# A change to a kernel

A Trainium2 kernel in raw Bass. Each change is traced through the code before it is run; then its result is given, and at the end why.

## The inputs

From the reference program:

~~~python
D_MODEL = 1024
BATCH = 1
SEQ = 512
DEPTH = 2
MEM_LEN = 256
Q_BLOCK = 128
NSA_Q_BLOCK = 32
N_BUCKETS = 32
MAX_DISTANCE = 128
RMS_EPS = 1e-6
ROPE_THETA = 10000.0
NEG_INF = -1e30
D_FF = 2816
A_HEADS = 8
A_KV = 2
A_GRP = A_HEADS // A_KV
A_DH = 64
CMP_LEN = 32
CMP_STRIDE = 16
SLC_LEN = 64
SLC_TOP = 16
WIN = 512
FORCE_BONUS = 1e3
B_HEADS = 8
B_DH = 64
IDX_HEADS = 8
IDX_DH = 32
IDX_TOPK_MAX = 256
C_HEADS = 8
C_Q_RANK = 256
C_KV_RANK = 128
C_DN = 64
C_DR = 32
C_DV = 64
D_HEADS = 4
D_DH = 64
D_DV = 128
X_HEADS = 4
X_DH = 128
N_BIAS_HEADS = A_HEADS + B_HEADS + D_HEADS
EV_SIZES = (A_HEADS * A_DH, 6 * A_KV * A_DH, 3 * A_HEADS,
            B_HEADS * B_DH, B_DH, B_DH, IDX_HEADS * IDX_DH, IDX_DH, IDX_HEADS)
EV_IN = sum(EV_SIZES)
EV_OUT = A_HEADS * A_DH + B_HEADS * B_DH
OD_SIZES = (C_Q_RANK, C_KV_RANK, C_DR, D_HEADS * 2 * D_DH, D_HEADS * 2 * D_DH, D_HEADS * D_DV)
OD_IN = sum(OD_SIZES)
OD_OUT = C_HEADS * C_DV + D_HEADS * D_DV
~~~

The reference program's inputs, by name, type and shape:

~~~text
x: float32 [1, 512, 1024]
mem: float32 [1, 256, 1024]
rel_bias_table: float32 [32, 20]
norm_pre: float32 [2, 4, 1024]
norm_post: float32 [2, 4, 1024]
mem_norm: float32 [2, 1024]
ffn_wg: float32 [2, 2, 1024, 2816]
ffn_wu: float32 [2, 2, 1024, 2816]
ffn_wd: float32 [2, 2, 2816, 1024]
ev_w_in: float32 [1, 1024, 2240]
ev_cmp_pe: float32 [1, 2, 32, 64]
ev_cmp_w: float32 [1, 2, 32, 64, 64]
ev_w_out: float32 [1, 1024, 1024]
od_w_in: float32 [1, 1024, 1952]
od_q_norm: float32 [1, 256]
od_kv_norm: float32 [1, 128]
od_w_uq: float32 [1, 256, 768]
od_w_ukv: float32 [1, 128, 1024]
od_lambda: float32 [1, 4, 64]
od_subln: float32 [1, 128]
od_w_out: float32 [1, 1024, 1024]
xa_wq: float32 [2, 1024, 512]
xa_wkv: float32 [2, 1024, 1024]
xa_wo: float32 [2, 512, 1024]
~~~

## The kernel

This version passes the check below. Parts that the changes do not touch are left out, as marked.

~~~python
import math
import numpy as np
import concourse.bass as bass
from concourse import mybir
F32, F32R, BF16, I32 = mybir.dt.float32, mybir.dt.float32r, mybir.dt.bfloat16, mybir.dt.int32
ACT, ALU = mybir.ActivationFunctionType, mybir.AluOpType
P = 128
D, T, MEM, DFF, DEPTH = 1024, 512, 256, 2816, 2
KC = D // P
NT = T // P
MT = MEM // P
FC = DFF // P
BUCKETS, MAX_DIST = 32, 128
A_HEADS, B_HEADS, C_HEADS, D_HEADS, X_HEADS = 8, 8, 8, 4, 4
BIAS_HEADS = A_HEADS + B_HEADS + D_HEADS
DH, IDX_HEADS, IDX_DH, TOPK = 64, 8, 32, 128
# ... lines 17 to 20 left out
EPS = 1e-6
# ... lines 22 to 24 left out
LINE = T + P - 1
LINE_BYTES = 128
RSQRT_SEED = float(0x5F340000)
NEWTON_A, NEWTON_B, HALLEY = 1.5254416, -0.5250442, 0.375
R = 4
HALF = (slice(0, T // 2), slice(T // 2, T))
# ... lines 31 to 33 left out
N_LOGIT, N_PROB, N_PROBT = 3, 5, 3
IDX_RING = 4
K_ORDER = (0, 2, 1, 3)
SCALE_AT, TURN_AT, OUT_AT = 3, 4, 6
DOWN_TILES = (8, 7, 7)
# ... lines 39 to 44 stand in the diff
def plan():
    units, chunks, u, c = {}, {}, 0, 0
    def add(name, nu, nc_):
        nonlocal u, c
        units[name], chunks[name] = u, c
# ... lines 50 to 80 left out
def build(nc, a):
    UNIT, CHUNK, N_UNITS = plan()
    JOBS = attention_jobs()
# ... lines 84 to 102 left out
    h_hi = keep.put("h_hi", [P, KC, T], F32R)
    h_lo = keep.put("h_lo", [P, KC, T], F32R)
    y_ffn = Region(at_h).put("y_ffn", [P, KC, T], F32)
    r_sb = keep.put("r_tok", [P, T], F32)
# ... lines 107 to 110 left out
    ident = keep.put("ident", [P, P], F32)
# ... lines 112 to 160 left out
    od = m.put("od_proj", [P, OD_IN, T], F32)
    dv = m.put("diff_v", [P, D_HEADS, NT, P], F32)
# ... lines 163 to 199 left out
    lines_dram = nc.dram_tensor("bias_lines", [BIAS_HEADS, LINE + 1], F32, kind="Internal").ap()
    line_rows = nc.dram_tensor("bias_line_rows", [BIAS_HEADS, P, LINE + 1], F32, kind="Internal").ap()
    bank = [nc.alloc_psum_tensor(f"bank{b}", [P, 512], F32) for b in range(8)]
    B_STAT, B_RT = 4, 5
    B_T, B_O = (6, 7), (3, 4)
    B_STEP = (6, 7)
    B_SPARE = 7
    scaled_y = [bank[6][:, h] for h in HALF]
    hi_copy = bank[7][:, HALF[0]].bitcast(F32R)
    r_half = (bank[B_RT][:, HALF[0]], bank[B_STAT][:, HALF[1]])
    def bank_of(name, c, half=0):
# ... lines 211 to 216 stand in the diff
    SQ_SLOTS = [t[:, h] for h in HALF for t in (step[0], step[1], sq[0], sq[1])]
    def sq_slot(i):
        half, c = divmod(i, KC)
# ... lines 220 to 226 stand in the diff
        return sems[name]
    raw_loaded = [sem(f"raw_loaded{j}") for j in range(R)]
    slot_taken = sem("slot_taken")
    hi_split = sem("hi_split")
    split_done = sem("split_done")
    unit_done = sem("unit_done")
    chunk_out = sem("chunk_out")
# ... lines 234 to 237 left out
    sq_done = sem("sq_done")
    sq_added = sem("sq_added")
    pre_added = sem("pre_added")
    stat_done = sem("stat_done")
# ... lines 242 to 250 left out
    lo_done = sem("lo_done")
    dve_done = sem("dve_done")
    turned = sem("turned")
    rows_done = sem("rows_done")
# ... lines 255 to 281 left out
    mla_ready = sem("mla_ready")
# ... lines 283 to 298 left out
    for kind, k in [("pre", 0), ("post", 1), ("pre", 1), ("mem", 0), ("post", 2), ("pre", 2), ("post", 3), ("pre", 3),
                    ("post", 4), ("pre", 4), ("post", 5), ("pre", 5), ("cq", 0), ("ckv", 0), ("sub", 0), ("mem", 1),
                    ("post", 6), ("pre", 6), ("post", 7), ("pre", 7), ("post", 8)]:
# ... lines 302 to 311 left out
    for kind, k in [("post", 1), ("mem", 0), ("post", 2), ("post", 3), ("post", 4), ("post", 5), ("mem", 1), ("post", 6),
                    ("post", 7), ("post", 8)]:
# ... lines 314 to 321 left out
    SPLIT, n_split = {}, 0
# ... lines 323 to 325 left out
        SPLIT[name] = n_split
        n_split += k
    TURN, n_turn = {}, 1
    for name, k in [("vg", 1), ("ev_v", 2), ("xv0", 4), ("dv", 4), ("xv1", 4)]:
        TURN[name] = n_turn
        n_turn += k
    V_ROWS = {"vg": 2, "ev_v": 3, "xv0": 10, "dv": 14, "xv1": 18}
    ev_heads = [h for f in range(A_HEADS // 2) for h in (f, f + 4)] + list(range(A_HEADS, A_HEADS + B_HEADS))
    STRIPS = {0: (ev_heads, ev_strip, [sem(f"ev_strip_in{j}") for j in range(4)], 2),
              2: (list(range(A_HEADS + B_HEADS, BIAS_HEADS)), od_strip, [sem(f"od_strip_in{j}") for j in range(3)], 1)}
    EV_POS = {h: k for k, h in enumerate(ev_heads)}
    def kind_of(job):
        phase, (kind, h, i) = job
# ... lines 339 to 342 left out
        s.update(opens=True, closes=True, turns=True)
# ... lines 344 to 350 left out
        if kind in ("slc", "win"):
# ... lines 352 to 381 left out
    SUB_AT = 5
    BUFS = [ev_bufs, x_bufs, od_bufs, od_bufs, x_bufs]
    INFO = [[kind_of((p, job)) for job in jobs] for p, jobs in enumerate(JOBS)]
    n_turns = 0
    for infos in INFO:
        for n, info in enumerate(infos):
            info["turn"] = n_turns
            n_turns += info["turns"]
            after = infos[n + 1]["out"][0] if n + 1 < len(infos) else None
            info["ends"] = after != info["out"][0]
    def out_rows(phase, f):
# ... lines 393 to 398 stand in the diff
    def strip_group(phase, s, size):
        return max(info["strip"] // size for info in INFO[phase][:s + 1])
    def first_of(phase, s, size):
        group = strip_group(phase, s, size)
# ... lines 403 to 405 left out
    def up_ready(engine, unit, k):
        if k < 3:
            engine.wait_ge(mla_chunk, 3 * unit + k + 1)
        else:
            engine.wait_ge(unit_done, UNIT["uq"] + unit + 1)
# ... lines 411 to 417 left out
    with nc.Block() as block:
        @block.sync
        def _(sp):
            sp.dma_start(ident[:], a["consts"][:, C_ID:C_ID + P]).then_inc(const_in, 16)
            sp.dma_start(gains[:], a["gains"]).then_inc(const_in, 16)
            sp.dma_start(row_ok[:], a["row_ok"]).then_inc(const_in, 16)
            def load(j, src, cols):
                sp.dma_start(raw[j][:, 0:cols], src).then_inc(raw_loaded[j], 16)
            def load_x(c):
                sp.dma_start(x[:, c, :], a["x"][:, c, :]).then_inc(x_in[c], 16)
            def stream(u0, n, source, first=0, cols=KC * P):
                for k in range(first, n):
                    if (n - k) % R == 0:
                        break
                    if u0 + k >= R:
                        sp.wait_ge(split_done, u0 + k - R + 1)
# ... lines 434 to 437 left out
                with sp.Fori(0, loops) as i:
                    for b in range(R):
                        sp.wait_ge(split_done, R * i + u0 + k + b - R + 1)
                        load((u0 + k + b) % R, source(R * i + k + b), cols)
            def ffn(f):
# ... lines 443 to 450 left out
                u0 = UNIT[f"down{f}"]
                with sp.Fori(0, KC // R) as i:
                    for b in range(3 * R):
                        n, part = b // 3, b % 3
                        at, t = P * sum(DOWN_TILES[:part]), P * DOWN_TILES[part]
                        sp.wait_ge(split_done, 3 * R * i + u0 + b - R + 1)
# ... lines 457 to 479 left out
        def _(pool):
# ... lines 481 to 529 left out
            def ffn(s, f):
                projection(f"up{f}", 2 * FC, s)
                u0 = UNIT[f"down{f}"]
# ... lines 533 to 536 left out
            def q_parts(k0, k1):
# ... lines 538 to 540 left out
                for k in range(k0, k1):
                    src, hi, lo = q_head(k)
# ... lines 543 to 613 left out
        def _(pe):
            def product(b, j, tile, hi, lo, first, last, n=T, at=0):
                w, out = slice(P * tile, P * tile + P), bank[b][:, at:at + n]
                pe.matmul(out, w_hi[j][:, w], hi, start=first, stop=False)
                pe.matmul(out, w_hi[j][:, w], lo, start=False, stop=False)
                return pe.matmul(out, w_lo[j][:, w], hi, start=False, stop=last)
            def chunk_of_unit(u, c, j, b, hi, lo, n=T):
                pe.wait_ge(split_done, u + 1)
                pe.wait_ge(chunk_out, c - R + 1)
                for k in range(KC):
                    mm = product(b, j, k, hi[:, k, 0:n], lo[:, k, 0:n], k == 0, k == KC - 1, n)
                mm.then_inc(unit_done, 1)
            def chunks(name, n, first, hi, lo, cols=T):
                u0, c0 = UNIT[name], CHUNK[name]
                for k in range(first, n):
                    if (n - k) % R == 0:
                        break
                    chunk_of_unit(u0 + k, c0 + k, (u0 + k) % R, (c0 + k) % R, hi, lo, cols)
                else:
                    return
                with pe.Fori(0, (n - k) // R) as i:
                    for b in range(R):
                        chunk_of_unit(R * i + u0 + k + b, R * i + c0 + k + b, (u0 + k + b) % R, (c0 + k + b) % R,
                                      hi, lo, cols)
# ... lines 638 to 685 left out
            def pre_norm(s, name):
                key, u0, c0 = ("pre", s), UNIT[name], CHUNK[name]
# ... lines 688 to 718 left out
            def pre_norm_by_halves(s, name):
                key, u0, c0 = ("pre", s), UNIT[name], CHUNK[name]
                for half in range(2):
                    for k in range(R):
                        if half == 0:
                            pe.wait_ge(split_done, u0 + k + 1)
                            pe.wait_ge(chunk_out, c0 + k - R + 1)
                        for c in range(4 * half, 4 * half + 4):
                            pe.wait_ge(lo_done, SPLIT[f"pre{s}"] + c + 1)
                            mm = product((c0 + k) % R, (u0 + k) % R, c, h_hi[:, c, :], h_lo[:, c, :], c == 0, c == KC - 1)
                        if half:
                            mm.then_inc(unit_done, 1)
# ... lines 731 to 735 left out
            def first_pre_norm():
                pe.wait_ge(split_done, 1)
                for c in range(KC):
                    pe.wait_ge(lo_done, c + 1)
                    mm = product(0, 0, c, h_hi[:, c, :], h_lo[:, c, :], c == 0, c == KC - 1)
                mm.then_inc(unit_done, 1)
                for k in range(1, R):
# ... lines 743 to 745 left out
                    pe.wait_ge(split_done, k + 1)
                    for c in range(KC):
                        mm = product(k, k, c, h_hi[:, c, :], h_lo[:, c, :], c == 0, c == KC - 1)
                    mm.then_inc(unit_done, 1)
# ... lines 750 to 752 left out
                pe.wait_ge(rows_done, 2)
                spare_unit("up0")
            def ffn(s, f):
# ... lines 756 to 761 left out
                u0, c0 = UNIT[name], CHUNK[name]
                for n in range(KC - 1):
                    for part, tiles in enumerate(DOWN_TILES):
                        u, k0 = u0 + 3 * n + part, sum(DOWN_TILES[:part])
                        pe.wait_ge(split_done, u + 1)
                        if part == 0:
                            pe.wait_ge(chunk_out, c0 + n - R + 1)
                        if n == 0:
                            pe.wait_ge(act_done, FC * f + k0 + tiles)
# ... lines 771 to 773 left out
                        mm.then_inc(unit_done, 1)
                for half, t in enumerate(HALF):
                    pe.wait_ge(chunk_out, c0 + (KC - 1 if half else KC - R))
                    for part, tiles in enumerate(DOWN_TILES):
                        u, k0 = u0 + 3 * (KC - 1) + part, sum(DOWN_TILES[:part])
                        pe.wait_ge(split_done, u + 1)
                        for k in range(k0, k0 + tiles):
                            mm = product(bank_of(name, KC - 1, half), u % R, k - k0, act_hi[:, k, t], act_lo[:, k, t], k == 0, k == FC - 1,
# ... lines 782 to 784 left out
                            if half == 1 and k == k0 + tiles - 1:
                                mm.then_inc(unit_done, 1)
                            if half == 1 and k == 3:
                                half_sums(s + 1, 0)
                            if half == 1 and k == 12:
                                turn_half(s + 1, 0)
# ... lines 791 to 800 stand in the diff
                probTs = BUFS[phase][2]
                n = len(infos)
                def logit(s):
                    j, info = j0 + s, infos[s]
                    banks = B_S[phase]
                    if s >= len(banks):
# ... lines 807 to 814 stand in the diff
                    if phase == 0 and s in (1, 2, 3, 4):
                        pe.wait_ge(k_lo_pool, 2 * s)
                    if phase == 0 and JOBS[0][s] == ("dsa", 0, 0):
                        pe.wait_ge(k_lo_pool, 9)
                    more = info["mask"] is not None
                    if info["k_lo"] is not None:
# ... lines 821 to 824 left out
                    if info["mask"] is not None:
                        mm = pe.matmul(out, ident_bf[:], info["mask"], start=False, stop=True)
                    mm.then_inc(qk_done, 1)
                def turn(s):
                    j, info = j0 + s, infos[s]
                    if not info["turns"]:
                        return
                    t, prob = info["turn"], probs_of(phase, s)
# ... lines 833 to 838 stand in the diff
                    mm.then_inc(probT_done, 1)
                def output(s):
                    info = infos[s]
                    if not info["turns"]:
                        return
                    t = info["turn"]
                    chunk, features, tokens = info["out"]
                    pe.wait_ge(probT_copied, t + 1)
                    if chunk >= 2 and info["opens"] and tokens.start == 0 and features.start == 0:
                        if phase == 2:
                            pe.wait_ge(sub_sq, chunk - 1)
                        else:
                            pe.wait_ge(lo_done, SPLIT[OUT_KEY[phase]] + chunk - 1)
# ... lines 852 to 866 left out
            def out_projection(name, s, mem):
                u0, c0 = UNIT[name], CHUNK[name]
# ... lines 869 to 876 left out
                def fill(share):
                    if share == 0:
                        pe.wait_ge(lo_done, SPLIT[f"mem{mem}"] + KC)
                    for k in MEM_SHARES[share]:
                        u, c = UNIT[f"xkv{mem}"] + k, CHUNK[f"xkv{mem}"] + k
                        chunk_of_unit(u, c, u % R, c % R, mem_hi, mem_lo, MEM)
                post_norm(s + 1, fill)
                fill(2)
            def even_mixer(s):
                pre_norm(s, "ev_in")
                c0 = CHUNK["ev_in"]
                def half_chunk(c, part):
                    u, b = UNIT["ev_in"] + c, c0 + c
                    if part == 0:
                        pe.wait_ge(split_done, u + 1)
# ... lines 892 to 894 left out
                    if part:
                        mm.then_inc(unit_done, 1)
# ... lines 897 to 908 left out
                pe.wait_ge(rows_done, V_ROWS["vg"] + 1)
# ... lines 910 to 914 left out
                pe.wait_ge(rows_done, V_ROWS["vg"] + 1)
                for k, src in enumerate((VS, VW)):
                    pe.wait_ge(chunk_out, c0 + src + 1)
# ... lines 918 to 925 left out
                pe.wait_ge(rows_done, V_ROWS["ev_v"] + 5)
# ... lines 927 to 931 left out
                pe.wait_ge(rows_done, V_ROWS["ev_v"] + 2 + 5)
                pe.wait_ge(pad_zero, 6)
                attention(0)
                pe.wait_ge(lo_done, SPLIT["ev_o"] + KC)
                out_projection("ev_out", s, 0)
            def cross(s, n):
                pre_norm_by_halves(s, f"xq{n}")
                for h in range(X_HEADS):
                    if h >= 2:
                        pe.wait_ge(rows_done, V_ROWS[f"xv{n}"] + h - 1)
                    pe.wait_ge(chunk_out, CHUNK[f"xkv{n}"] + X_HEADS + h + 1)
                    turn_rows(f"xv{n}", h, xkv[:, X_HEADS + h, :], MT)
                pe.wait_ge(rows_done, V_ROWS[f"xv{n}"] + X_HEADS)
                pe.wait_ge(chunk_out, CHUNK[f"xq{n}"] + X_HEADS)
                attention(1 if n == 0 else 4)
                u0, c0 = UNIT[f"xo{n}"], CHUNK[f"xo{n}"]
                pe.wait_ge(lo_done, SPLIT[f"xo{n}"] + X_HEADS)
                for c in range(R):
                    pe.wait_ge(split_done, u0 + c // 2 + 1)
# ... lines 951 to 954 left out
                    if c % 2:
                        mm.then_inc(unit_done, 1)
                for half, t in enumerate(HALF):
                    for c in range(R, KC):
                        pe.wait_ge(split_done, u0 + c // 2 + 1)
# ... lines 960 to 962 left out
                        for k in range(X_HEADS):
                            mm = product(bank_of(f"xo{n}", c), (u0 + c // 2) % R, X_HEADS * (c % 2) + k, h_hi[:, k, t],
                                         h_lo[:, k, t], k == 0, k == X_HEADS - 1, T // 2, T // 2 * half)
                        mm.then_inc(half_done if half == 0 or c % 2 == 0 else unit_done, 1)
                        if half == 1 and c == R:
                            half_sums(s + 1, 0)
                        if half == 1 and c == R + 2:
                            turn_half(s + 1, 0)
# ... lines 971 to 994 stand in the diff
                        n = NT * h + i
                        mm = pe.matmul(bank[B_STAT][:, n:n + 1], diff_sq[:, h, P * i:P * i + P], ones[:],
                                       start=n == 0, stop=n == NT * D_HEADS - 1, skip_group_check=True)
                mm.then_inc(stat_done, 1)
                uq, ukv, c0 = UNIT["uq"], UNIT["ukv"], CHUNK["uq"]
                jv = ukv % R
                pe.wait_ge(lo_done, SPLIT["ckv"] + 1)
                def up_queries(unit):
                    pe.wait_ge(split_done, uq + unit + 1)
                    for m_ in range(4):
                        for k in range(2):
                            mm = product((c0 + m_) % R, (uq + unit) % R, 2 * m_ + k, cq_hi[:, k, :], cq_lo[:, k, :],
                                         k == 0, k == 1)
                        mm.then_inc(*((mla_chunk, 1) if m_ < 3 else (unit_done, 1)))
                up_queries(0)
                pe.wait_ge(split_done, ukv + 1)
# ... lines 1011 to 1021 left out
                for m_ in range(4):
                    mm = product((c0 + m_) % R, jv, m_, ckv_hi[:], ckv_lo[:], True, True)
                    mm.then_inc(*((mla_chunk, 1) if m_ < 3 else (unit_done, 1)))
                pe.wait_ge(chunk_out, c0 + 12)
                pe.wait_ge(q_nope, 4 + 4 + NT)
                pe.wait_ge(mla_ready, 4)
# ... lines 1028 to 1037 left out
                pe.wait_ge(lo_done, SPLIT["od_o"] + C_HEADS)
                pe.wait_ge(sub_lo, D_HEADS)
# ... lines 1040 to 1054 left out
        def _(act):
            def pre_norm_parts(s):
# ... lines 1057 to 1061 left out
                for c in range(KC):
# ... lines 1063 to 1067 left out
                    act.activation(h_hi[:, c, :], x[:, c, :], ACT.Copy, scale=gains[:, g:g + 1]).then_inc(hi_done, 1)
# ... lines 1069 to 1072 left out
            def pre_norm_halves(s, name, y):
# ... lines 1074 to 1080 left out
                for i in range(2 * KC):
# ... lines 1082 to 1087 left out
                    act.activation(h_hi[:, c, t], x[:, c, t], ACT.Copy, scale=gains[:, g:g + 1]).then_inc(hi_done, 1)
                    square(i)
                pre_norm_r(s)
            def first_half(s, name, y, c):
                src = bank[bank_of(name, c)][:, HALF[0]]
                act.wait_ge(half_done, HALF0[s] + c - HALVED[s][0] + 1)
                act.activation(post_buf(s, c)[:, HALF[0]], src, ACT.Square).then_inc(sq_done, 1)
                act.activation(y[:, c, HALF[0]], src, ACT.Copy).then_inc(half_copied, 1)
            def last_half(s, name, y, c):
                src = bank[bank_of(name, c, 1)][:, HALF[1]]
                if c % 2:
                    act.wait_ge(unit_done, UNIT[name] + (3 * KC if len(HALVED[s]) == 1 else c // 2 + 1))
                else:
                    act.wait_ge(half_done, HALF0[s] + 4 + (c - 4) // 2 + 1)
                act.activation(post_buf(s, c)[:, HALF[1]], src, ACT.Square).then_inc(last_sq if c == KC - 1 else sq_done, 1)
                act.activation(y[:, c, HALF[1]], src, ACT.Copy).then_inc(chunk_out, 1)
            def pre_norm_r(s):
                act.wait_ge(r_turned, SQ["pre", s]["rt"] + 1)
                act.activation(r_sb[:], bank[B_RT][:], ACT.Copy).then_inc(r_copied, 1)
# ... lines 1107 to 1109 left out
            def squares(s, name, y, n0=0, n1=KC):
                key = ("post", s)
                last_unit = UNIT[name] + LAST_UNITS[name.rstrip("0123")]
                for c in range(n0, n1):
                    src = y[:, c, :]
                    if c == KC - 1:
                        act.wait_ge(unit_done, last_unit)
                        src = bank[(CHUNK[name] + c) % R][:]
                    else:
                        act.wait_ge(chunk_out, CHUNK[name] + c + 1)
                    if c >= 3:
                        act.wait_ge(sq_added, ADD[key] + c - 2)
                    act.activation((sq_sum if c == 0 else sq[c % 2])[:], src, ACT.Square).then_inc(sq_done, 1)
# ... lines 1123 to 1133 left out
            def ffn(s, f, before=None):
                if s:
                    pre_norm_halves(s, *before)
                c0 = CHUNK[f"up{f}"]
                with act.Fori(0, FC // 2) as i:
                    for p in range(2):
# ... lines 1140 to 1149 stand in the diff
                act.wait_ge(turned, n + 1)
                src = bank[B_T[n % 2]][:].rearrange("p (i t) -> p i t", i=NT)[:, :, frm:frm + DH]
                return act.activation(dst[:, :, to:to + DH], src, ACT.Copy)
            def load_strip(phase, k):
                heads, bufs, strip_in, _ = STRIPS[phase]
                src = bass.AP(line_rows.tensor, P * (LINE + 1) * heads[k] + P - 1, [[LINE, P], [1, T]])
                act.dma_start(bufs[k % len(bufs)][:], src).then_inc(strip_in[k % len(bufs)], 16)
# ... lines 1157 to 1163 stand in the diff
                    heads, bufs, _, size = STRIPS[phase]
                def exp(s):
                    j, info = j0 + s, infos[s]
                    act.wait_ge(logit_done, j + 1)
# ... lines 1168 to 1172 left out
                    if s >= N_PROB:
                        act.wait_ge(probT_done, infos[s - N_PROB]["turn"] + 1)
                    prob = probs_of(phase, s)
                    for g, (at, w, _, _) in enumerate(info["parts"]):
                        ins = act.activation(prob[:, at:at + w], logits[s % N_LOGIT][:, at:at + w], ACT.Exp, scale=-1.0,
                                             bias=neg_max[:, j % 8, g:g + 1], accum_out=row_sum[:, j % 8, g:g + 1])
                    ins.then_inc(exp_done, 1)
                def copy(s):
# ... lines 1181 to 1188 left out
                    act.activation(probTs[t % N_PROBT][0:info["rows"], 0:w], bank[B_T[t % 2]][0:info["rows"], 0:w],
                                   ACT.Copy).then_inc(probT_copied, 1)
                def output_leaves(s):
                    f = infos[s]["out"][0]
                    act.wait_ge(pv_done, infos[s]["turn"] + 1)
                    src = bank[B_O[f % 2]]
                    if phase == 2:
                        act.activation(diff_o[:, f, :], src[:], ACT.Copy).then_inc(diff_out, 1)
                        act.activation(diff_sq[:, f, :], src[:], ACT.Square).then_inc(sub_sq, 1)
                    else:
# ... lines 1199 to 1204 stand in the diff
                        exp(s)
                    if s > OUT_AT and infos[s - OUT_AT - 1]["ends"]:
                        output_leaves(s - OUT_AT - 1)
                    if s in hooks:
                        hooks[s]()
            def memory(n, split_key):
                act.wait_ge(lo_done, SPLIT[split_key] + KC)
# ... lines 1212 to 1223 left out
            def even_mixer(s):
# ... lines 1225 to 1232 left out
                act.wait_ge(rows_done, V_ROWS["vg"] + 1)
# ... lines 1234 to 1255 left out
                for b in range(2):
                    copy_half("ev_v", b, v_pad[b][0], 0, 0)
                    copy_half("ev_v", b, v_pad[b][1], DH, DH).then_inc(rows_done, 1)
                act.wait_ge(cmp_zero, 3)
                act.wait_ge(cmp_done, 1)
                for g in range(2):
                    act.activation(kc[DH * g:DH * g + DH, GC * g:GC * g + N_CMP], bank[4][0:DH, N_CMP * g:N_CMP * g + N_CMP],
                                   ACT.Copy).then_inc(rows_done, 1)
                act.wait_ge(cmp_done, 2)
                act.activation(vcT[:], bank[5][0:DH, 0:2 * N_CMP], ACT.Copy).then_inc(rows_done, 1)
                act.wait_ge(cmp_done, 3)
                for g in range(2):
                    cols = slice(DH * g, DH * g + DH)
                    act.activation(vc[GC * g:GC * g + N_CMP, cols], bank[4][0:N_CMP, P + DH * g:P + DH * g + DH],
                                   ACT.Copy).then_inc(rows_done, 1)
# ... lines 1271 to 1275 left out
            def cross(s, n):
                pre_norm(s)
                for h in range(X_HEADS):
                    copy_rows(f"xv{n}", h, xv[:, h, :, :], MT)
                attention(1 if n == 0 else 4)
                halved_squares(s + 1, f"xo{n}", x_y)
            def odd_mixer(s):
                pre_norm_halves(s, "down2", y_ffn)
                first_strips(2)
                c0 = CHUNK["od_in"]
                for k in range(2):
                    act.wait_ge(chunk_out, c0 + CQ + k + 1)
                    act.activation(sq[k][:], od[:, CQ + k, :], ACT.Square).then_inc(sq_done, 1)
                act.wait_ge(stat_done, SQ["cq", 0]["stat"] + 1)
                act.activation(sq[0][:], od[:, CKV, :], ACT.Square).then_inc(sq_done, 1)
# ... lines 1291 to 1301 stand in the diff
                b0 = CHUNK["uq"]
                for k in range(4):
                    up_ready(act, 1, k)
                    src = bank[(b0 + k) % R]
                    act.activation(mla_q[0:DN, 2 * k, :], src[0:DN, :], ACT.Copy).then_inc(q_nope, 1)
                    act.activation(mla_q[0:DN, 2 * k + 1, :], src[DN:P, :], ACT.Copy).then_inc(chunk_out, 1)
# ... lines 1308 to 1313 left out
                def sub_high(h):
                    act.wait_ge(sub_normed, h + 1)
                    act.activation(h_hi[:, 4 + h, :], diff_o[:, h, :], ACT.Copy).then_inc(sub_hi, 1)
                attention(3, hooks={SUB_AT * (h + 1) + 2: lambda h=h: sub_high(h) for h in range(D_HEADS)})
                act.wait_ge(sub_lo, D_HEADS)
# ... lines 1319 to 1329 left out
            act.activation(lines[:, 0:512], bank[6][0:BIAS_HEADS, :], ACT.Copy).then_inc(rows_done, 1)
            act.activation(lines[:, 512:LINE + 1], bank[7][0:BIAS_HEADS, 0:LINE + 1 - 512], ACT.Copy).then_inc(rows_done, 1)
            act.wait_ge(rows_done, 2)
# ... lines 1333 to 1336 left out
            act.activation(ident_bf[:], ident[:], ACT.Copy).then_inc(lam_exp, 1)
# ... lines 1338 to 1349 left out
        def _(dve):
            n_small = [0]
            def small(ins):
                n_small[0] += 1
                ins.then_inc(dve_done, 1)
                dve.wait_ge(dve_done, n_small[0])
            rs_at = [0]
            def rsqrt_op(k, d, at=0, w=NT):
# ... lines 1358 to 1362 left out
                if k == 0:
                    ins = dve.tensor_scalar(value, stat, 1.0 / d, EPS, ALU.mult, ALU.add)
                elif k == 1:
                    ins = dve.tensor_scalar(y0.bitcast(I32), value.bitcast(I32), -0.5, RSQRT_SEED, ALU.mult, ALU.add)
                elif k == 2:
                    ins = dve.scalar_tensor_tensor(part, value, HALLEY * NEWTON_B, y0, ALU.mult, ALU.mult)
                elif k == 3:
                    ins = dve.tensor_tensor(t, part, y0, ALU.mult)
                elif k == 4:
                    ins = dve.scalar_tensor_tensor(y1, t, HALLEY * NEWTON_A, y0, ALU.add, ALU.mult)
                elif k == 5:
                    ins = dve.scalar_tensor_tensor(part, value, HALLEY ** -2, y1, ALU.mult, ALU.mult)
                elif k == 6:
                    ins = dve.tensor_tensor(t, part, y1, ALU.mult)
                elif k == 7:
                    ins = dve.tensor_tensor(t_sb, part, y1, ALU.mult)
                elif k == 8:
                    ins = dve.scalar_tensor_tensor(part, t, -10.0 / 3.0, t_sb, ALU.add, ALU.mult)
# ... lines 1381 to 1468 left out
            def leave(name, c, unit, dst, r):
                dve.wait_ge(unit_done, UNIT[name] + unit)
                b = bank_of(name, c)
                dve.tensor_tensor(dst, bank[b][:, 0:r.shape[-1]], r, ALU.mult).then_inc(chunk_out, 1)
# ... lines 1473 to 1495 left out
            def ffn(s, f):
                u0, c0 = UNIT[f"up{f}"], CHUNK[f"up{f}"]
# ... lines 1498 to 1531 left out
            def attention(phase, hooks={}):
# ... lines 1533 to 1536 left out
                def logit(s):
# ... lines 1538 to 1546 left out
                    for g, (at, w, bias, _) in enumerate(info["parts"]):
                        ins = dve.tensor_tensor_reduce(
# ... lines 1549 to 1556 left out
                def scale(s):
# ... lines 1558 to 1566 left out
                    for g, (at, w, _, gate_) in enumerate(info["parts"]):
                        out, r = prob[:, at:at + w], coef[:, j % 8, g:g + 1]
                        if gate_ is None:
                            ins = dve.tensor_scalar(out, out, r, None, ALU.mult)
                        else:
                            ins = dve.tensor_scalar(out, out, r, gate_, ALU.mult, ALU.mult)
# ... lines 1573 to 1589 left out
            def even_mixer(s):
# ... lines 1591 to 1598 left out
                for tile, at_ in ((v_pad[0][0], DH), (v_pad[0][1], 0), (v_pad[1][0], DH), (v_pad[1][1], 0), (v_pad[2][1], 0)):
                    dve.memset(tile[:, :, at_:at_ + DH], 0.0).then_inc(pad_zero, 1)
# ... lines 1601 to 1643 left out
                dve.wait_ge(chunk_out, CHUNK["ev_in"] + EV_IN)
# ... lines 1645 to 1651 left out
            def cross(s, n):
                for h in range(X_HEADS):
                    leave(f"xq{n}", h, h + 1, xq[:, h, :], r_sb[:])
                attention(1 if n == 0 else 4)
                halved_chunks(s + 1, f"xo{n}", x_y, lambda c: c // 2 + 1)
                seam_halves(s + 1, f"xo{n}", x_y)
# ... lines 1658 to 1670 stand in the diff
                                                 ALU.mult, ALU.mult).then_inc(mla_ready, 1)
                    for k, c in enumerate(cs):
# ... lines 1673 to 1679 stand in the diff
                small(dve.tensor_tensor(step[1][e, :], od[0:DR, KR, :], rope_t[0:DR, 0, :], ALU.mult))
                small(dve.tensor_tensor(step[0][e, :], od[DR:2 * DR, KR, :], rope_t[DR:2 * DR, 1, :], ALU.mult))
                dve.tensor_tensor(step[1][e, :], step[1][e, :], step[0][e, :], ALU.add).then_inc(krope_done, 1)
                for k in range(4):
                    up_ready(dve, 0, k)
                    dve.tensor_tensor(rope_x[k][:], bank[(CHUNK["uq"] + k) % R][:], rope_t[:, k % 2, :],
                                      ALU.mult).then_inc(chunk_out, 1)
                dve.wait_ge(chunk_out, CHUNK["uq"] + 4)
# ... lines 1688 to 1691 left out
                dve.tensor_copy(mla_k[e, :, :], step[1][e, :].unsqueeze(1).to_broadcast([DR, C_HEADS, T])).then_inc(mla_ready, 1)
                for k in range(4):
                    up_ready(dve, 2, k)
                    dve.tensor_copy(mla_k[0:DN, 2 * k + 1, :], bank[(CHUNK["uq"] + k) % R][DN:P, :]).then_inc(chunk_out, 1)
# ... lines 1696 to 1704 left out
                hooks = {SUB_AT * (h + 1) + 1: lambda h=h: norm_sub(h) for h in range(D_HEADS)}
# ... lines 1706 to 1764 left out
def tiles(w, kt, cols):
    return w.reshape(kt, P, cols, P).transpose(2, 1, 0, 3).reshape(cols, P, kt * P)
def vectors(g):
    return g.reshape(-1, P).T
def kernel(x, mem, rel_bias_table, norm_pre, norm_post, mem_norm, ffn_wg, ffn_wu, ffn_wd,
# ... lines 1770 to 1774 left out
    ins = {"consts": consts, "onehot": onehot, "row_ok": row_ok}
# ... lines 1776 to 1787 left out
    at = np.cumsum((0,) + sizes)
    qa, kva, ga, qb, kb, vb, iq, ik, iw = (w[:, at[n]:at[n + 1]] for n in range(9))
    pair = [qa[:, DH * h:DH * h + DH] for c in range(4) for h in (c, c + 4)]
    cols = [iq, ik, ik, ik, ik, vb, ga, iw, ik, kb, kb, qb, kva] + pair
    ins["w_ev_in"] = tiles(np.concatenate(cols, 1), KC, EV_IN)
    w = ev_w_out[0]
    rows = [w[DH * h:DH * h + DH] for c in range(4) for h in (c, c + 4)] + [w[A_HEADS * DH:]]
    ins["w_ev_out"] = tiles(np.concatenate(rows, 0), KC, KC)
    w = ev_cmp_w[0].reshape(2, CMP_LEN // 2, 2, DH, DH)
    ins["cmp_w"] = w.transpose(2, 3, 0, 1, 4).reshape(P, 2, CMP_LEN // 2, DH)
    ins["cmp_pe"] = np.concatenate([ev_cmp_pe[0].transpose(2, 0, 1)] * 2)
# ... lines 1799 to 1805 stand in the diff
    q = np.concatenate([rot[:, :4], swapped[:, :4], rot[:, 4:], swapped[:, 4:]], 1).reshape(256, 4 * P), q[:, :, :DN].reshape(256, 4 * P)
    ins["w_uq"] = tiles(np.concatenate(q, 1), 2, C_HEADS).reshape(2, 4, P, 2 * P).transpose(0, 2, 1, 3).reshape(2, P, D)
    kv = od_w_ukv[0].reshape(P, C_HEADS, 2, DN).transpose(0, 2, 1, 3)
    ins["w_ukv"] = kv.reshape(1, P, D)
    ins["w_xq"] = np.stack([tiles(w, KC, X_HEADS) for w in xa_wq])
    ins["w_xkv"] = np.stack([tiles(w, KC, 2 * X_HEADS) for w in xa_wkv])
    wo = np.stack([tiles(w, X_HEADS, KC) for w in xa_wo])
    ins["w_xo"] = wo.reshape(DEPTH, KC // 2, 2, P, 512).transpose(0, 1, 3, 2, 4).reshape(DEPTH, KC // 2, P, D)
    nc = bacc.Bacc("TRN2", target_bir_lowering=False, num_devices=1)
    arrays, aps = {}, {}
    for name, value in ins.items():
        arrays[f"in_{name}"] = np.ascontiguousarray(value)
# ... lines 1818 to 1823 left out
~~~

## The check

Each version is built for the chip and then run in the instruction-level simulator with its race detector on. The run must end, and the outputs must be finite and agree with the reference within bounds. A version can fail by a data race, a semaphore race, a deadlock, NaN or inf, wrong values, a read of memory that it has not written, or a refusal by the build. The simulator fills memory that was never written with NaN and refuses most reads of bytes that still belong to an earlier tile. The race detector takes semaphore waits and drains, with what follows from them, as order. Queue order serves between TensorE's matmuls and transposes, except in the row-tile case below; on another engine it does not order a compute instruction's write after an earlier compute instruction's read, whatever the distance. It also counts as data races, when nothing orders them, two engines on one PSUM bank and 32-partition quadrant, reads included; two matmuls from different row tiles of one tiling mode into one bank and quadrant; and two Pool instructions in which different Q7 cores both read or both write the same 16 partitions, the cores being counted from each operand's start partition. A wait on an engine's compute instruction covers its earlier compute instructions. Most reads of SBUF or PSUM bytes last written under another tensor's name are refused, padding included.

## Change 1, to the kernel above

~~~diff
--- before.py
+++ after.py
@@ -39,6 +39,9 @@
 EV_IN, OD_IN = 19, 16
 IQ, IK, VG, KB, QB, KCMP, VCMP, KS, VS, KW, VW, QA = 0, 2, 3, 4, 5, 9, 10, 11, 12, 13, 14, 15
 CQ, CKV, KR, DQ, DK, DVT = 0, 2, 3, 4, 8, 12
+OD_ORDER = (CQ, CQ + 1, CKV) + tuple(t + h for h in range(D_HEADS) for t in (DQ, DK, DVT)) + (KR,)
+OD_FIRST = 7
+OD_FILL = (3,) * 8 + (3, 2) * 8 + (1,) * 8
 C_ID, C_CAUSAL, C_ROPE, C_END = 0, P, P + T, P + 3 * T
 G_PRE, G_POST, G_MEM, G_Q, G_KV, G_SUB = 0, 64, 128, 144, 146, 147
 G_END = 148
@@ -211,6 +214,8 @@
         kind = name.rstrip("0123")
         if kind in ("up", "ev_in", "od_in") and c == R:
             return B_SPARE
+        if kind == "od_in" and c >= OD_FIRST:
+            return (c + 1) % 2
         if kind == "down" and c == KC - 1 and half == 1:
             c -= 1
         return (CHUNK[name] + c) % R
@@ -220,7 +225,7 @@
         return sq_sum[:, HALF[half]] if c == 0 else SQ_SLOTS[(c - 1 + 7 * half) % 8]
     def post_buf(s, c):
         return (step[0], step[1], sq[0], sq[1])[c - 4] if len(HALVED[s]) > 1 else sq[1]
-    B_S = [(0, 1, 2) if n == 3 else (0, 1, 2, 5) for n in range(5)]
+    B_S = [(0, 1, 2, 5), (0, 1, 2, 5), (2, 5), (0, 1, 2), (0, 1, 2, 5)]
     sems = {}
     def sem(name):
         sems.setdefault(name, nc.alloc_semaphore(name))
@@ -393,6 +398,17 @@
         if JOBS[phase][0][0] != "mla":
             return slice(0, P), f
         return slice(DV // 2 * (f % 2), DV // 2 * (f % 2) + DV // 2), f // 2
+    fill_of, fill_end, n_fill = [], {}, 8 * OD_FIRST
+    for at_step, count in enumerate(OD_FILL):
+        fill_of.append([divmod(n, KC) for n in range(n_fill, n_fill + count)])
+        n_fill += count
+        for c, k in fill_of[-1]:
+            if k == KC - 1:
+                fill_end[c] = at_step
+    assert n_fill == KC * OD_IN
+    DV_STEP = {h: 2 * (fill_end[OD_ORDER.index(DVT + h)] // 2) + 2 for h in range(1, D_HEADS)}
+    def dv_bank(h):
+        return B_T[(INFO[2][DV_STEP[h] - TURN_AT - 1]["turn"] + 1) % 2 if h else TURN["dv"] % 2]
     def probs_of(phase, s):
         kind, f, i = JOBS[phase][s]
         return cmp_prob[:, f % 2, i, :] if kind == "cmp" else BUFS[phase][1][s % N_PROB]
@@ -791,10 +807,11 @@
                 if s == 7:
                     half_sums(8, 1)
                     turn_half(8, 1)
-            def turn_rows(key, k, src, tiles):
+            def turn_rows(key, k, src, tiles, to=None):
                 n = TURN[key] + k
+                to = B_T[n % 2] if to is None else to
                 for i in range(tiles):
-                    mm = pe.transpose(bank[B_T[n % 2]][:, P * i:P * i + P], src[:, P * i:P * i + P], ident[:])
+                    mm = pe.transpose(bank[to][:, P * i:P * i + P], src[:, P * i:P * i + P], ident[:])
                 mm.then_inc(turned, 1)
             def attention(phase, hooks={}):
                 infos, j0 = INFO[phase], JOB0[phase]
@@ -807,8 +824,10 @@
                         pe.wait_ge(logit_done, j - len(banks) + 1)
                     if info["mask"] is not None and JOBS[phase][s][1] == 0:
                         pe.wait_ge(mask_done, JOBS[phase][s][2])
-                    if phase == 2 and s == 3:
-                        pe.wait_ge(lo_done, SPLIT["ckv"] + 1)
+                    if phase == 2 and s == 1:
+                        pe.wait_ge(mla_ready, 3)
+                    if phase == 2 and JOBS[2][s][2] == 0 and JOBS[2][s][0] == "diff0":
+                        pe.wait_ge(chunk_out, CHUNK["od_in"] + OD_ORDER.index(DK + JOBS[2][s][1]) + 1)
                     out = bank[banks[s % len(banks)]][:, 0:info["w"]]
                     if phase == 0 and JOBS[0][s][2] == 0 and JOBS[0][s][0] in ("slc", "dsa"):
                         pe.wait_ge(q_lo_done, info["strip"] + 1)
@@ -833,6 +852,8 @@
                     pe.wait_ge(scaled, j + 1)
                     if t >= infos[0]["turn"] + 2:
                         pe.wait_ge(probT_copied, t - 1)
+                    if phase == 2 and s + TURN_AT - 1 in DV_STEP.values():
+                        pe.wait_ge(rows_done, V_ROWS["dv"] + 1 + list(DV_STEP.values()).index(s + TURN_AT - 1) + 1)
                     for b in range(info["blocks"]):
                         mm = pe.transpose(bank[B_T[t % 2]][0:info["rows"], P * b:P * b + P],
                                           prob[:, P * b:P * b + info["rows"]], ident[:])
@@ -971,24 +992,35 @@
             def odd_mixer(s):
                 pre_norm(s, "od_in")
                 c0 = CHUNK["od_in"]
-                chunks("od_in", 8, R + 1, h_hi, h_lo)
                 pe.wait_ge(sq_done, SQ["cq", 0]["sq"] + 2)
                 sums(sq[0], NT, True, False)
                 sums(sq[1], NT, False, True).then_inc(stat_done, 1)
-                chunks("od_in", 12, 8, h_hi, h_lo)
+                u0 = UNIT["od_in"]
+                chunk_of_unit(u0 + 5, c0 + 5, (u0 + 5) % R, bank_of("od_in", 5), h_hi, h_lo)
                 turn_r(("cq", 0), NT)
                 pe.wait_ge(sq_done, SQ["ckv", 0]["sq"] + 1)
                 sums(sq[0], NT, True, True).then_inc(stat_done, 1)
-                chunks("od_in", OD_IN, 12, h_hi, h_lo)
+                pe.wait_ge(chunk_out, c0 + OD_ORDER.index(DVT) + 1)
+                turn_rows("dv", 0, od[:, DVT, :], NT)
+                chunk_of_unit(u0 + 6, c0 + 6, (u0 + 6) % R, bank_of("od_in", 6), h_hi, h_lo)
                 pe.wait_ge(mla_ready, 2)
                 turn_r(("ckv", 0), NT)
-                for h in range(D_HEADS):
-                    if h >= 2:
-                        pe.wait_ge(rows_done, V_ROWS["dv"] + h - 1)
-                    pe.wait_ge(chunk_out, c0 + DVT + h + 1)
-                    turn_rows("dv", h, od[:, DVT + h, :], NT)
-                pe.wait_ge(rows_done, V_ROWS["dv"] + D_HEADS)
-                attention(2)
+                pe.wait_ge(rows_done, V_ROWS["dv"] + 1)
+                def fill(step_):
+                    for h, at_ in DV_STEP.items():
+                        if at_ == step_:
+                            pe.wait_ge(chunk_out, c0 + OD_ORDER.index(DVT + h) + 1)
+                            turn_rows("dv", h, od[:, DVT + h, :], NT, dv_bank(h))
+                    for c, k in fill_of[step_] if step_ < len(fill_of) else ():
+                        if k == 0:
+                            pe.wait_ge(split_done, u0 + c + 1)
+                            pe.wait_ge(chunk_out, c0 + c - 1)
+                        mm = product(bank_of("od_in", c), (u0 + c) % R, k, h_hi[:, k, :], h_lo[:, k, :],
+                                     k == 0, k == KC - 1)
+                        if k == KC - 1:
+                            mm.then_inc(unit_done, 1)
+                attention(2, {n: lambda n=n: fill(n) for n in range(len(JOBS[2]))})
+                pe.wait_ge(chunk_out, c0 + OD_IN)
                 pe.wait_ge(sub_sq, D_HEADS)
                 for h in range(D_HEADS):
                     for i in range(NT):
@@ -1140,10 +1172,10 @@
                         act.wait_ge(chunk_out, 4 * i + c0 + 2 * p + 1)
                         act.activation(gate[p][:], gate[p][:], ACT.Silu).then_inc(silu_done, 1)
                 halved_squares(s + 1, f"down{f}", y_ffn)
-            def copy_rows(key, k, dst, tiles):
+            def copy_rows(key, k, dst, tiles, frm=None):
                 n = TURN[key] + k
                 act.wait_ge(turned, n + 1)
-                src = bank[B_T[n % 2]][:, 0:P * tiles].rearrange("p (i t) -> p i t", i=tiles)
+                src = bank[B_T[n % 2] if frm is None else frm][:, 0:P * tiles].rearrange("p (i t) -> p i t", i=tiles)
                 act.activation(dst, src, ACT.Copy).then_inc(rows_done, 1)
             def copy_half(key, k, dst, frm, to):
                 n = TURN[key] + k
@@ -1157,7 +1189,7 @@
             def first_strips(phase):
                 for k in range(len(STRIPS[phase][1])):
                     load_strip(phase, k)
-            def attention(phase, hooks={}):
+            def attention(phase, hooks={}, early={}):
                 infos, j0 = INFO[phase], JOB0[phase]
                 logits, _, probTs = BUFS[phase]
                 if phase in STRIPS:
@@ -1199,6 +1231,8 @@
                         rows, chunk = out_rows(phase, f)
                         act.activation(h_hi[rows, chunk, :], src[rows, :], ACT.Copy).then_inc(hi_done, 1)
                 for s in range(len(infos) + OUT_AT + 1):
+                    if s in early:
+                        early[s]()
                     if TURN_AT <= s < len(infos) + TURN_AT:
                         copy(s - TURN_AT)
                     if s < len(infos):
@@ -1291,11 +1325,11 @@
                 for k in range(2):
                     act.wait_ge(mla_ready, k + 1)
                     act.activation(cq_hi[:, k, :], od[:, CQ + k, :], ACT.Copy).then_inc(hi_done, 1)
-                for h in range(D_HEADS):
-                    copy_rows("dv", h, dv[:, h, :, :], NT)
+                copy_rows("dv", 0, dv[:, 0, :, :], NT)
                 act.wait_ge(mla_ready, 3)
                 act.activation(ckv_hi[:], od[:, CKV, :], ACT.Copy).then_inc(hi_done, 1)
-                attention(2)
+                attention(2, early={at_: lambda h=h: copy_rows("dv", h, dv[:, h, :, :], NT, dv_bank(h))
+                                    for h, at_ in DV_STEP.items()})
                 act.wait_ge(logit_done, JOB0[3])
                 act.dma_start(rope_t[:], a["consts"][:, C_ROPE:C_END].rearrange("p (k t) -> p k t", k=2)).then_inc(aux_in, 16)
                 act.dma_start(od_causal[:], a["consts"][:, C_CAUSAL:C_CAUSAL + T]).then_inc(aux_in, 16)
@@ -1658,13 +1692,13 @@
             def odd_mixer(s):
                 def leave_to(c0, c1):
                     for c in range(c0, c1):
-                        leave("od_in", c, c + 1, od[:, c, :], r_sb[:])
-                leave_to(0, 8)
-                dve.wait_ge(chunk_out, CHUNK["od_in"] + 8)
+                        leave("od_in", c, c + 1, od[:, OD_ORDER[c], :], r_sb[:])
+                leave_to(0, 5)
+                dve.wait_ge(chunk_out, CHUNK["od_in"] + 5)
                 for key, d, cs, g0, lo in ((("cq", 0), 2 * P, (CQ, CQ + 1), G_Q, (cq_lo[:, 0, :], cq_lo[:, 1, :])),
                                            (("ckv", 0), P, (CKV,), G_KV, (ckv_lo[:],))):
                     rsqrt(key, NT, d)
-                    leave_to(*((8, 12) if key[0] == "cq" else (12, OD_IN)))
+                    leave_to(*((5, 6) if key[0] == "cq" else (6, 7)))
                     dve.wait_ge(r_turned, SQ[key]["rt"] + 1)
                     for k, c in enumerate(cs):
                         dve.scalar_tensor_tensor(od[:, c, :], od[:, c, :], gains[:, g0 + k:g0 + k + 1], bank[B_RT][:],
@@ -1673,7 +1707,8 @@
                         hi = cq_hi[:, k, :] if key[0] == "cq" else ckv_hi[:]
                         dve.wait_ge(hi_done, SPLIT[key[0]] + k + 1)
                         dve.tensor_tensor(lo[k], od[:, c, :], hi.bitcast(F32), ALU.subtract).then_inc(lo_done, 1)
-                attention(2)
+                attention(2, {at_ + 1: lambda c=c: leave_to(c, c + 1) for c, at_ in fill_end.items()})
+                dve.wait_ge(chunk_out, CHUNK["od_in"] + OD_IN)
                 rsqrt(("sub", 0), NT * D_HEADS, DV)
                 dve.wait_ge(aux_in, AUX["od"])
                 e = slice(DN, DN + DR)
@@ -1799,7 +1834,7 @@
     w = od_w_in[0]
     cq, ckv, kr, rest = w[:, :256], w[:, 256:384], w[:, 384:416], w[:, 416:]
     cols = [cq, ckv, kr, kr[:, 16:], kr[:, :16], kr, kr, rest]
-    ins["w_od_in"] = tiles(np.concatenate(cols, 1), KC, OD_IN)
+    ins["w_od_in"] = tiles(np.concatenate(cols, 1), KC, OD_IN)[list(OD_ORDER)]
     ins["w_od_out"] = tiles(od_w_out[0], KC, KC)
     q = od_w_uq[0].reshape(256, C_HEADS, DN + DR)
     rot, swapped = q[:, :, DN:], np.concatenate([q[:, :, DN + DR // 2:], q[:, :, DN:DN + DR // 2]], 2)
~~~

### Trace

1. The hunks, in order.
   - Constants: `OD_ORDER` (new column order), `OD_FIRST`, `OD_FILL`.
   - `bank_of`: od_in chunks from 7 go to banks 0/1. `B_S[2]` becomes (2, 5).
   - Plan tables: `fill_of`, `fill_end`, `DV_STEP`, `dv_bank` (banks 6/7).
   - PE `turn_rows` takes a bank. `logit` waits on `mla_ready` 3 and `chunk_out`. `turn` waits on `rows_done`.
   - PE `odd_mixer`: chunks 5 and 6 before attention, 7 to 15 inside it. The block `chunks("od_in", 8, R + 1, ...)` is gone.
   - ACT: `copy_rows` takes a bank, attention takes `early`. One dv copy comes before attention, three inside.
   - DVE: `leave_to` writes `od[:, OD_ORDER[c], :]`, with counts 5, 6, 7 and then hooks.
   - Host: `w_od_in` is permuted.

2. Tables by hand. `OD_ORDER` = 0,1,2,4,8,12,5,9,13,6,10,14,7,11,15,3, sixteen distinct entries matching the permuted weights. `OD_FILL` sums to 24 + 40 + 8 = 72, and 56 + 72 = 128, so the assertion holds. `fill_end`: 7→2, 8→5, 9→7, 10→10, 11→14, 12→17, 13→20, 14→23, 15→31. `DV_STEP`: 1→6, 2→16, 3→24.

3. Do the fill banks collide with chunks not yet left? Chunk 7 goes to bank 0 and chunk 8 to bank 1. With CHUNK["od_in"] ≡ 3 mod 4, chunks 5 and 6 sit in banks 0 and 1 and the alternation continues. The plan body is left out, but the printed sizes (19 for ev_in, the other printed groups multiples of 4) give that residue if nothing else is added. `pe.wait_ge(chunk_out, c0 + c - 1)` covers chunk c-2, the last user of the same bank. Bank 2 last held chunk 3, and job 0 waits for `chunk_out` c0+5, which covers it.

4. Bank 5 at logit step 1: the DVE reads `bank[B_RT]` in the ckv multiply. `pe.wait_ge(mla_ready, 3)` comes after that read. Closed.

5. Can the fill waits lock? Chunk 9 starts at step 5 and needs chunk 7, left in DVE hook 3. Chunk 12 starts at step 14 and needs chunk 10, hook 11. Chunk 15 starts at step 24 and needs chunk 13, hook 21. Each hook lies at an earlier step. At step 6 `turn_rows` for h=1 needs chunk 8, left in DVE hook 6. The loop bodies are left out; with the fill after logit(6), the DVE has what step 6 needs. The last hook, 32, must lie in the DVE loop, which has to reach at least len + `SCALE_AT` steps for the scales. No cycle is shown.

6. B_T reuse, assuming alternate jobs turn (the job list is left out). At step 16 dv 2 takes the bank of job 9's turn t0+4. Output(9) at step 15 waits `probT_copied` ≥ t0+5, if output lags by `OUT_AT` = 6. The next turn into that bank, job 13, waits `rows_done` ≥ 14+1+1+1 = 17, which is the dv 2 copy. For h=1 the value is 16 at turn(3), for h=3 it is 18 at turn(21). Head outputs come later than these waits. Closed on those terms.

7. Operands of the logits. `DK+1` has index 7, wait c0+8. `DK+2` is 10, wait c0+11. `DK+3` is 13, wait c0+14. The matching DQ has a lower index each time, so the cumulative count covers it.

8. The removed block next. `chunks("od_in", 8, R + 1, ...)` ran chunks 5, 6, 7, each with `pe.wait_ge(chunk_out, c - R + 1)`, hence c0+2, c0+3, c0+4. All three stood before `sums(sq[1], NT, False, True).then_inc(stat_done, 1)`. So `stat_done` used to carry the knowledge that chunks 0 to 3 had left their banks.

9. Who depended on it? ACT in `odd_mixer` waits `chunk_out` c0+1 and c0+2 for its two cq squares, then `act.wait_ge(stat_done, SQ["cq", 0]["stat"] + 1)`, then `act.activation(sq[0][:], od[:, CKV, :], ACT.Square)`. CKV is slot 2, chunk 2, written by DVE `leave`, whose increment takes `chunk_out` to c0+3. ACT has no wait for c0+3 of its own. The printed lines run directly from that square into the `mla_ready` loop of the diff.

10. Does the new PE path still carry it? After `pre_norm`, PE executes `pe.wait_ge(sq_done, SQ["cq", 0]["sq"] + 2)`, the two sums and the `stat_done` increment. `sq_done` comes from ACT, which knows c0+2 only. `chunk_of_unit(u0 + 5, c0 + 5, ...)` now stands after the increment, and it waits c0+5-4+1 = c0+2 anyway. `sums` is left out, but receives only a source, a tile count and flags, no chunk number.

11. Could `pre_norm` cover chunk 2? It handles units 0 to 4, its last in spare bank 7. Its body is left out. The DVE leaves use `r_sb`, copied by ACT after the PE turn of r, so the leaves follow the main norm work. `split_done` for unit 4 is tied to slot reuse, which turns on the PE's reading of weights, not on a bank being left. No printed line gives `chunk_out` ≥ c0+3.

12. Could DVE program order help? `leave(2)` follows `leave(1)` on the DVE. ACT observes chunk 1's completion, which covers earlier DVE work, not later work. The write of `od[:, 2, :]` by DVE and its read by ACT therefore have no order. In time the write probably lands first, since the PE sums intervene, but that is not a wait. The Trainium skill's "The Big Picture" states that engines synchronize only through semaphores.

13. Other `od` readers: KR is chunk 15, guarded by `dve.wait_ge(chunk_out, CHUNK["od_in"] + OD_IN)`. DVT 0 is index 5, guarded by a wait for c0+6. The up-projections after attention wait c0+16 before reusing banks 0 and 1. The DVE waits c0+5 before normalising cq. These close.

14. Weighing: the schedule, bank and bias of the new interleaving hold as far as printed. One access lost its transitive order: ACT's Square of `od[:, CKV, :]` against the DVE write of chunk 2. It is present on every schedule for a detector that goes by waits and drains, and it precedes attention, so it would be met first. The forecast is a data race; the residual doubt is a wait inside the unprinted `pre_norm` or `sums`.

Verdict before the run: it fails with a data race (chance of passing: 14 in 100).

### Result

The version failed with a data race.

~~~text
RaceCondition: Single-core race (core 0)
READ(od_proj_133) without proper synchronization with prior op WRITE(od_proj_133) which is DVE instruction #1546, but this READ is only synchronized with DVE instructions through #1545.
Prior Instruction I-17219 : DVE TensorTensor wait:S[unit_done]>=250 out=[dt.float32@od_proj_133_set+1024:[[8192, 128], [1, 512]]] in=[dt.float32@bank1_set:[[512, 128], [1, 512]], dt.float32@r_tok_65_set:[[512, 128], [1, 512]]] op=AluOpType.mult  update:S[chunk_out]++1
Current Instruction I-13900 : ACT Activation wait:S[stat_done]>=17 out=[dt.float32@sq0_66_set:[[512, 128], [1, 512]]] in=[dt.float32@od_proj_133_set+1024:[[8192, 128], [1, 512]], 0, 1, 0] func=ActivationFunctionType.Square  update:S[sq_done]++1
~~~

## Trying a fix

Steps 8 to 12 found it: `od_proj_133` at +1024 is `od[:, CKV, :]`, written from `bank1` by DVE #1546. The ACT Square waits only `stat_done` 17, which reaches DVE #1545. ACT needs its own `chunk_out` wait for that slot; `stat_done` carries none.

~~~diff
--- before.py
+++ after.py
@@ -1322,4 +1322,5 @@
                     act.activation(sq[k][:], od[:, CQ + k, :], ACT.Square).then_inc(sq_done, 1)
                 act.wait_ge(stat_done, SQ["cq", 0]["stat"] + 1)
+                act.wait_ge(chunk_out, c0 + OD_ORDER.index(CKV) + 1)
                 act.activation(sq[0][:], od[:, CKV, :], ACT.Square).then_inc(sq_done, 1)
                 for k in range(2):
~~~

The new wait is for c0 + 3, which only the DVE leave of chunk 2 completes, so the write precedes the Square. That leave needs unit 2 from `pre_norm` and no later ACT result, so no cycle arises. The remaining risk is a fault the race hid in the interleaved attention: tensors sharing bytes with `h_hi` or `od`, the order of hooks in left-out loops, or a bank pairing. The printed counts agree, which favours a pass. Chance of passing: 77 in 100.

The patched version passed the check.

The pass confirms that the wait closes the reported race and that the check finds no further fault; the patched version was not run on a chip. The patch cures the fault and gives up nothing that the change set out to do: ACT is held only until the chunk that it reads has been left. A wait on PE for `chunk_out` c0+3 ahead of the `stat_done` increment would also order the read; it was not tried. The bank pairings, waits and hooks of the interleaved attention were not tested hunk by hunk.

## Why change 1 failed

The deciding rule is the check's: between engines, order comes from semaphore waits and drains, with what follows from them. Before the change, PE's waits for bank reuse stood ahead of its `stat_done` increment and ordered the read indirectly. The Trainium skill's "The Big Picture" says that engines run in parallel and synchronize only through semaphores, so a chip is exposed too: a late DVE write would give ACT a stale or partly written chunk.

The trace in hindsight. The forecast was right, and steps 8 to 10 and 12 decided it. The fill ends, `DV_STEP` and the `rows_done` values 16, 17 and 18 recount correctly. Step 3 inferred CHUNK["od_in"] ≡ 3 mod 4 with the plan body left out; the message's `bank1` for chunk 2 confirms it. The doubts of steps 10 and 11 about `sums` and the unprinted `pre_norm` are settled: neither supplies c0+3. Step 6 assumed that alternate jobs turn, and step 5 assumed the left-out loop bodies. The pass of the patched version shows no deadlock or reported race there, though it does not confirm those details.

To carry over. When work is moved past a semaphore increment, list every wait that stood before that increment and check whether another engine, waiting on it, relied on one of them to order a read or a write of its own. Here a wait for bank reuse on PE was also the only order between a DVE write and an ACT read.
